# A change to a kernel

A Trainium2 kernel in raw Bass. Each change is traced through the code before it is run; then its result is given, and at the end why.

## The inputs

From the reference program:

~~~python
D_MODEL = 1024
BATCH = 1
SEQ = 256
DEPTH = 2
CHUNK = 64
RMS_EPS = 1e-6
DN_HEADS = 4
DN_DK = 128
DN_DV = 128
DN_CONV = 4
DN_QKV = 2 * DN_HEADS * DN_DK + DN_HEADS * DN_DV
DN_VAL = DN_HEADS * DN_DV
RET_HEADS = 4
RET_DK = 128
RET_DV = 128
RET_QK = RET_HEADS * RET_DK
RET_VAL = RET_HEADS * RET_DV
ROPE_BASE = 10000.0
GN_EPS = 1e-5
POOL_WINDOWS = (2, 4, 8, 16)
POOL_GROUPS = 4
POOL_GROUP = 128
POOL_WIDTH = POOL_GROUPS * POOL_GROUP
N_BRANCH = 3
D_FF = -(-8 * D_MODEL // (3 * 256)) * 256
IN_SIZES = (DN_QKV, DN_VAL, DN_HEADS, DN_HEADS, RET_QK, RET_QK, RET_VAL, RET_VAL, POOL_WIDTH, N_BRANCH * D_MODEL)
D_IN = sum(IN_SIZES)
HEAD_DIM = 64
ROPE_THETA = 10000.0
NORM_EPS = 1e-6
BLOCK = 128
A_HEADS = 6
IDX_HEADS = 8
IDX_DIM = 64
TOPK_MAX = 256
B_GROUPS = ((128, 1), (512, 4), (2048, 16))
B_HEADS_PER_GROUP = 4
B_HEADS = B_HEADS_PER_GROUP * len(B_GROUPS)
C_HEADS = 8
C_KV_HEADS = 2
C_WINDOW = 128
N_BRANCHES = 3
D_FF_2 = 4 * D_MODEL
def setup_inputs(seed=0):
    out = dict(first_inputs(seed))
    for name, value in second_inputs(seed + 1).items():
        if name != "x":
            out[name + "_2"] = value
    return out
def setup_inputs(seed=0):
    import zlib
    import numpy as np
    out = dict(_drawn_inputs(seed))
    spreads = {}
    factors = {'attn_norm_2': 3.274, 'idx_k_norm_2': 5.746, 'sinks_2': 8.0}
    for name, (base, spread) in spreads.items():
        noise = np.random.default_rng([zlib.crc32(name.encode()), seed]).standard_normal(out[name].shape)
        drawn = base * np.exp(spread * noise) if base else spread * noise
        out[name] = __import__('jax').numpy.asarray(drawn.astype(out[name].dtype))
    for name, factor in factors.items():
        out[name] = (out[name] * factor).astype(out[name].dtype)
    return out
~~~

## The kernel

This version passes the check below. Parts that the changes do not touch are left out, as marked.

~~~python
from contextlib import ExitStack
from itertools import chain
import numpy as np
import concourse.bass as bass
from concourse import mybir
F32 = mybir.dt.float32
F32R = mybir.dt.float32r
I32 = mybir.dt.int32
OP = mybir.AluOpType
AF = mybir.ActivationFunctionType
AX = mybir.AxisListType.X
P = 128
# ... lines 13 to 26 left out
    at = 0
# ... lines 28 to 66 left out
def plan():
    jobs, at = {}, [0]
    def add(name, layer, ntile, nk, ring=None, lead=False, tokens=False, chunks=None):
# ... lines 70 to 72 left out
        for m0 in range(0, ntile, 1 if tokens else 2):
            j.banks[m0] = next(ring) if ring else m0 // 2
# ... lines 75 to 78 left out
    for L in (0, 1):
# ... lines 80 to 85 left out
        jobs["mix", L] = [next(four), next(four)]
        add("gate0", L, 8, 8, four)
        add("gate1", L, 8, 8, four)
        add("wdn", L, 8, 4, four)
# ... lines 90 to 95 left out
    for L in (2, 3):
# ... lines 97 to 103 left out
        add("gate1", L, 8, 8, two)
# ... lines 105 to 128 left out
    def at(self, *name):
        return self.sem, self.value[name] if self.counted else 1
# ... lines 131 to 151 left out
def run(steps, fill):
    for n in steps:
        for _ in range(n):
            next(fill, None)
def mixers(delta, pooling):
    yield 1
    for i, n in enumerate(delta):
        yield n
        if i > 6:
            next(pooling, None)
def after_step(steps, n, prepare):
    for i, s in enumerate(steps):
        yield s
        if i == n:
            prepare()
# ... lines 167 to 185 left out
FIRST_BRANCH = ("wdn", "wa")
BRANCH_BEFORE = {"wpool": "wdn", "wret": "wpool", "wb": "wa", "wc": "wb"}
ROPES = [(0, 2, "q2a"), (2, 2, "q2a"), (4, 2, "q2a"), (6, 2, "q2a"), (8, 1, "key"), (9, 1, "q2a"), (10, 1, "q2a")]
ROPES += [(m, 2, "q2b") for m in range(11, 27, 2)]
def program(nc, ins, out):
    with ExitStack() as ctx:
# ... lines 192 to 207 left out
        a_dn, v_dn, g_dn, e_dn = (signal(n) for n in ("delta_act", "delta_dve", "delta_pool", "delta_pe"))
# ... lines 209 to 214 left out
        at = [16640]
# ... lines 216 to 274 left out
        XY = slot(12, 2)
# ... lines 276 to 310 left out
        BRANCH = {"wdn": (BR0, OD, "gate0", GT), "wpool": (BR1, PC, "gate1", XY), "wret": (BR0, OR, "gate2", GT),
                  "wa": (BR0, OO[:, 0:768], "gate0", GT), "wb": (BR0, OO[:, 768:1280], "gate1", REL), "wc": (BR2, OO[:, 1280:2304], "gate2", GT)}
# ... lines 313 to 384 left out
        def attention(index, attend):
# ... lines 386 to 388 left out
            for x in rounds:
                g = attend(x)
                next(g)
                yield 1
                if before is not None:
                    next(before)
                yield 1
                next(g)
                if before is not None:
                    next(before)
                yield 1
                if before is not None:
                    next(before, None)
# ... lines 402 to 459 left out
        def scalar(a):
# ... lines 461 to 476 left out
            def project(name, L, evac=None, hook=None):
                for chunks, done in JOBS[name, L].steps():
                    for i in chunks:
                        for s in STAGED[i]:
                            split(s)
                    if hook and len(chunks) == 2:
                        hook()
                    for m0 in done:
                        if evac:
                            a.wait_ge(*proj.at(name, L, m0))
                            evac(m0)
                    yield
# ... lines 489 to 622 left out
            def branch_high(name, L, *ready):
                nk = JOBS[name, L].nk
                a.wait_ge(*ready)
                if name == "wdn":
                    a.wait_ge(*g_ret.at("rot", L, 3))
                a.copy(BRANCH[name][0][0][:, 0:nk, :].rearrange("p k t -> p (k t)"), BRANCH[name][1]).then_inc(*a_br.up("high", name, L))
            def branch(name, L, merged=False):
                gate, dst = BRANCH[name][2:]
                def begin():
                    for j in (0, 2):
                        a.wait_ge(*v_evac.at(gate, L, 2 * j + 2))
                        d = dst[:, 512 * j:512 * j + 1024]
                        act(d, d, AF.Sigmoid).then_inc(*a_br.up("gate", name, L, j))
                begin()
                if not merged:
                    yield from project(name, L)
                    return
                for chunks, done in JOBS[name, L].steps():
                    for i in chunks:
                        for s in STAGED[i]:
                            split(s)
                    for m0 in done:
                        if m0:
                            merge(name, L, m0 // 2 - 1)
                    yield
                merge(name, L, 3)
            def merge(name, L, j):
                a.wait_ge(*gated(name, L, 2 * j))
                a.copy(FH[:, 2 * j:2 * j + 2, :], v3(pair(YY, j))).then_inc(*a_br.up("sum", L, j))
            def by_rows(name, L, settle={}):
                job = JOBS[name, L]
                for k in range(job.nchunk):
                    for i in STAGED[job.first + k]:
                        split(i)
                    if k in settle:
                        settle[k]()
            def first(L):
                norm = f"mixpre{L}"
                cw = Q("conv", L).rearrange("p (m i) -> p m i", i=4)
                U3, A3 = v3(U), v3(QKV)
                def silu(m0):
                    c = slice(m0 * T, (m0 + 2) * T)
                    a.wait_ge(*v_dn.at("conv", L, m0 + 1))
                    act(QKV[:, c], QKV[:, c], AF.Silu).then_inc(*a_dn.up("qkv", L, m0))
                    if m0 < 8:
                        a.wait_ge(*a_dn.now())
                        act(SQ[:, c], QKV[:, c], AF.Square).then_inc(*a_dn.up("sq", L, m0))
                def conv(m0):
                    a.wait_ge(*v_evac.at("qkv", L, m0))
                    for m in (m0, m0 + 1):
                        act(A3[:, m, :], U3[:, m, :], AF.Copy, scale=cw[:, m, 3:4]).then_inc(*a_dn.up("tap", L, m))
                    if m0 > 2:
                        silu(m0 - 4)
                def hook():
                    factor(norm)
                    a.wait_ge(s_small[L], 16)
                    a.copy(SW[:, :, 0:8], sm3).then_inc(*a_dn.up("SW", L))
                def rv(m0):
                    a.wait_ge(*v_norm.at("turned", norm))
                    act(RV[:, 512 * m0:512 * m0 + 512], copy_of("rv", L, m0)[:, :], AF.Copy, scale=RST[:, m0:m0 + 1]).then_inc(*a_evac.up("rv", L, m0))
                qkv = project("qkv", L, conv, hook)
                next(qkv)
                next(qkv)
                a.wait_ge(*v_dn.at("ab", L))
                dn = delta(L)
                next(dn)
                next(qkv)
                next(dn)
# ... lines 691 to 705 stand in the diff
                next(fill, None)
                a.wait_ge(*proj.at("wdn", L, 6))
                branch_high("wret", L, *v_ret.at("out", L))
                rest(fill)
                rest(branch("wret", L, merged=True))
                ln_exp()
                by_rows("wout", L)
                post_finish(f"mixpost{L}", "wout", L, f"ffnpre{L}")
                def product(i):
                    a.wait_ge(*v_ffn.at("product", L, i))
                    a.copy(FH[:, i, :], FT[:, 512 * (i % 4):512 * (i % 4) + T]).then_inc(*a_ffn.up("high", L, i))
                def ffn(m0):
                    i = m0 // 2
                    f = FT[:, 512 * (i % 4):512 * (i % 4) + 512]
                    if i:
                        product(i - 1)
                    a.wait_ge(*v_evac.at("gu", L, m0))
                    act(f[:, 0:T], f[:, 0:T], AF.Silu).then_inc(*a_ffn.up("silu", L, i))
                gu = project("gu", L, ffn, lambda: factor(f"ffnpre{L}"))
                if L == 0:
                    rest(gu)
                else:
                    for _ in range(8):
                        next(gu)
                    run(positions(), gu)
                    rest(gu)
                by_rows("down", L, {1: lambda: product(21), 3: ln_exp})
                post_finish(f"ffnpost{L}", "down", L, "mixpre1" if L == 0 else "attn2")
            def positions():
                yield 6
                for name in ("sin", "cos"):
                    yield 1
                    yield 1
                    a.wait_ge(*v_rope.at("angle", name))
                    dst = SIN if name == "sin" else COS
                    act(dst, dst, AF.Sin).then_inc(*a_rope.up(name))
            def second(L):
                norm = f"attn{L}"
                def keys():
                    a.wait_ge(*e_rope.at("half", L))
                    dst = REL[:, 256:512]
                    act(dst, bank[3][:, 0:T], AF.Ln, scale=1.0 / 64, bias=C("eps6")).then_inc(*a_rope.up("keylog", L))
                    a.wait_ge(*a_rope.now())
                    act(dst, dst, AF.Exp, scale=-0.5).then_inc(*a_rope.up("keyunit", L))
                def key(m0):
                    if m0 == 8:
                        a.wait_ge(*v_rope.at("key", L))
                        act(REL[:, 0:T], QF[:, 8 * T:9 * T], AF.Square).then_inc(*a_rope.up("keysquare", L))
                    if m0 == 10:
                        keys()
                def v_first(m0):
                    a.wait_ge(*v_norm.at("turned", norm))
                    act(VT[:, 960 * m0:960 * m0 + 512], copy_of("v2a", L, m0)[:, :], AF.Copy, scale=RST[:, m0:m0 + 1]).then_inc(*a_evac.up("v2a", L, m0))
                def v_second(m0):
                    b, r = copy_of("v2b", L, m0), RST[:, m0:m0 + 1]
                    act(VT[:, 960 * m0 + 512:960 * m0 + 960], b[:, 0:448], AF.Copy, scale=r)
                    act(IW[:, 8 * m0:8 * m0 + 8], b[:, 448:456], AF.Copy, scale=r).then_inc(*a_evac.up("v2b", L, m0))
                rest(project("q2a", L, key, lambda: factor(norm)))
                rest(project("v2a", L, v_first))
                rest(project("v2b", L, v_second))
                def index(half):
                    nk = 128 * (half + 1)
                    per = 512 // nk
                    rel = REL[:, 0:8 * nk].rearrange("p (c n t) -> p c n t", c=2, t=nk)
                    if half:
                        a.wait_ge(*v_att.at("score", L, 0))
                    for c in range(2):
                        for k in range(4 // per):
# ... lines 774 to 803 left out
                fill = chain(project("q2b", L), project("gate0", L),
                             after_step(project("gate1", L), 5, lambda: branch_high("wa", L, *a_att.at("OO", L, 1))),
                             branch("wa", L),
                             after_step(project("gate2", L), 5, lambda: wb_high()),
                             branch("wb", L))
                def wb_high():
                    a.wait_ge(*proj.at("wa", L, 6))
                    branch_high("wb", L, *a_att.at("OO", L, 5))
                run(attention(index, attend), fill)
                branch_high("wc", L, *a_att.at("OO", L, 9))
                rest(fill)
# ... lines 815 to 866 left out
        def vector(v):
# ... lines 868 to 877 left out
            def project(name, L, evac=None, hook=None):
                for chunks, done in JOBS[name, L].steps():
                    for i in chunks:
                        for s in STAGED[i]:
                            split(s)
                    if hook and len(chunks) == 2:
                        hook()
                    for m0 in done:
                        if evac:
                            evac(m0)
                    yield
            def bank_of(name, L, m0):
                return bank[JOBS[name, L].banks[m0]]
            def scaled(name, L, dst):
                def evac(m0):
                    v.wait_ge(*proj.at(name, L, m0))
                    tt(v3(dst[:, m0 * T:(m0 + 2) * T]), v3(bank_of(name, L, m0)), wide(RSB[:, :], 1, 2), OP.mult).then_inc(*v_evac.up(name, L, m0))
                return evac
# ... lines 896 to 1068 left out
            def branch_low(name, L):
                nk = JOBS[name, L].nk
                (h, lo), src = BRANCH[name][:2]
                v.wait_ge(*a_br.at("high", name, L))
                tt(lo[:, 0:nk, :].rearrange("p k t -> p (k t)"), src, h[:, 0:nk, :].rearrange("p k t -> p (k t)").bitcast(F32),
                   OP.subtract).then_inc(*v_br.up("low", name, L))
            def branch(name, L, merged=False):
                gate = BRANCH[name][3]
                def evac(m0):
                    c, b = slice(m0 * T, (m0 + 2) * T), bank_of(name, L, m0)
                    if m0 % 4 == 0:
                        v.wait_ge(*a_br.at("gate", name, L, m0 // 2))
                    v.wait_ge(*proj.at(name, L, m0))
                    if name in FIRST_BRANCH:
                        tt(YY[:, c], b[:, :], gate[:, c], OP.mult).then_inc(*v_evac.up(name, L, m0))
                        return
                    tt(gate[:, c], b[:, :], gate[:, c], OP.mult).then_inc(*v_evac.up(name, L, m0))
                    if m0 == 6:
                        v.wait_ge(*v_evac.now())
                        v.wait_ge(*gated(BRANCH_BEFORE[name], L, m0))
                        tt(YY[:, c], YY[:, c], gate[:, c], OP.add).then_inc(*v_br.up("sum", name, L, m0))
                    if merged and m0:
                        merge(L, m0 // 2 - 1)
                yield from project(name, L, evac)
                if merged:
                    merge(L, 3)
            def merge(L, j):
                v.wait_ge(*a_br.at("sum", L, j))
                tt(FL[:, 2 * j:2 * j + 2, :], v3(pair(YY, j)), FH[:, 2 * j:2 * j + 2, :].bitcast(F32), OP.subtract).then_inc(*v_br.up("merged", L, j))
            def by_rows(name, L, settle={}):
                job = JOBS[name, L]
                for k in range(job.nchunk):
                    for i in STAGED[job.first + k]:
                        split(i)
                    if k in settle:
                        settle[k]()
            def first(L):
                norm = f"mixpre{L}"
                cw = Q("conv", L).rearrange("p (m i) -> p m i", i=4)
                U3, A3 = v3(U), v3(QKV)
                def conv(m0):
                    scaled("qkv", L, U)(m0)
                    if m0:
                        taps(m0 - 2)
                def taps(m0):
                    for m in (m0, m0 + 1):
                        v.wait_ge(*a_dn.at("tap", L, m))
                        for j in range(1, 4):
                            x = stt(A3[:, m, j:T], U3[:, m, 0:T - j], cw[:, m, 3 - j:4 - j], A3[:, m, j:T], OP.mult, OP.add)
                            if j < 3:
                                x.then_inc(*v_dn.up())
                                v.wait_ge(*v_dn.now())
                        x.then_inc(*v_dn.up("conv", L, m))
                def hook():
                    factor(norm)
                    v.wait_ge(*a_dn.at("SW", L))
                    tt(SW[:, :, 8:16], sm3, SW[:, :, 0:8].bitcast(F32), OP.subtract).then_inc(*v_dn.up("SW", L))
                qkv = project("qkv", L, conv, hook)
                next(qkv)
                next(qkv)
                two = bank[1][:, 0:32].rearrange("p (s c) -> p s c", s=2)
                v.wait_ge(*e_dn.at("ab", L))
                v.tensor_copy(tmp2, two[:, :, 8:16]).then_inc(*v_dn.up())
                v.wait_ge(*v_dn.now())
                tt(AB2, two[:, :, 0:8], tmp2, OP.add).then_inc(*v_dn.up("absum", L))
                v.wait_ge(*v_dn.now())
                v.wait_ge(*v_norm.at("turned", norm))
                tt(AB2, AB2, wide(RST[:, :], 2, 8), OP.mult).then_inc(*v_dn.up("ab", L))
                v.wait_ge(*v_dn.now())
                dn = delta(L)
                next(dn)
                next(qkv)
                next(dn)
# ... lines 1142 to 1148 stand in the diff
                def gate2(m0):
                    if m0 == 0:
                        v.wait_ge(*v_evac.at("wdn", L, 6))
                    scaled("gate2", L, GT)(m0)
                def gate0(m0):
                    if m0 == 0:
                        v.wait_ge(s_swap[2], 32 * (L + 1))
                        v.wait_ge(s_swap[3], 32 * (L + 1))
                    scaled("gate0", L, GT)(m0)
                def rqk(m0):
                    j = m0 // 2
                    if j == 0:
                        tt(COSR, C("cos"), RSB[:, :], OP.mult).then_inc(*v_ret.up())
                        tt(SINR, C("sin"), RSB[:, :], OP.mult).then_inc(*v_ret.up())
                        v.wait_ge(*v_ret.now())
                    if j > 1:
                        v.wait_ge(s_swap[j - 2], 32 * (L + 1))
                    v.wait_ge(*proj.at("rqk", L, m0))
                    b = v3(bank_of("rqk", L, m0))
                    tt(v3(pair(TS, j % 2)), b, wide(SINR, 1, 2), OP.mult).then_inc(*v_ret.up("sin", L, j))
                    tt(v3(pair(RQK, j)), b, wide(COSR, 1, 2), OP.mult).then_inc(*v_evac.up("rqk", L, m0))
                def wdn():
                    v.wait_ge(*a_pool.at("out", L, 1))
# ... lines 1172 to 1181 stand in the diff
                next(fill, None)
                branch_low("wret", L)
                rest(fill)
                rest(branch("wret", L, merged=True))
                by_rows("wout", L)
                post_finish(f"mixpost{L}", "wout", L, f"ffnpre{L}")
                def f_(i):
                    return FT[:, 512 * (i % 4):512 * (i % 4) + 512]
                def ffn_low(i):
                    v.wait_ge(*a_ffn.at("high", L, i))
                    tt(FL[:, i, :], f_(i)[:, 0:T], FH[:, i, :].bitcast(F32), OP.subtract).then_inc(*v_ffn.up("low", L, i))
                def product(i):
                    v.wait_ge(*a_ffn.at("silu", L, i))
                    tt(f_(i)[:, 0:T], f_(i)[:, 0:T], f_(i)[:, T:2 * T], OP.mult).then_inc(*v_ffn.up("product", L, i))
                def ffn(m0):
                    i = m0 // 2
                    v.wait_ge(*proj.at("gu", L, m0))
                    tt(v3(f_(i)), v3(bank_of("gu", L, m0)), wide(RSB[:, :], 1, 2), OP.mult).then_inc(*v_evac.up("gu", L, m0))
                    if i > 1:
                        ffn_low(i - 2)
                    if i:
                        product(i - 1)
                gu = project("gu", L, ffn, lambda: factor(f"ffnpre{L}"))
                if L == 1:
                    for _ in range(8):
                        next(gu)
                    run(positions(), gu)
                rest(gu)
                by_rows("down", L, {0: lambda: ffn_low(20), 1: lambda: product(21), 2: lambda: ffn_low(21)})
                post_finish(f"ffnpost{L}", "down", L, "mixpre1" if L == 0 else "attn2")
            def positions():
                ang, n = ROPE[:, 0:256], ROPE[:, 256:512]
                yield 4
                v.wait_ge(s_pos, 16)
                v.tensor_copy(ang, POS[:, 0:T]).then_inc(*v_rope.up())
                v.wait_ge(*v_rope.now())
                v.wait_ge(s_c2, 16)
                ts(ang, ang, C2("inv"), None, OP.mult).then_inc(*v_rope.up())
                v.wait_ge(*v_rope.now())
                big, two_pi = 12582912.0, 2.0 * np.pi
                c2, c3 = SPLIT_PI
                for name, dst, turn in (("sin", SIN, 0.0), ("cos", COS, 0.25)):
                    ts(n, ang, 1.0 / two_pi, turn, OP.mult, OP.add).then_inc(*v_rope.up())
                    v.wait_ge(*v_rope.now())
                    ts(n, n, big, None, OP.add).then_inc(*v_rope.up())
                    v.wait_ge(*v_rope.now())
                    ts(n, n, big, None, OP.subtract).then_inc(*v_rope.up())
                    v.wait_ge(*v_rope.now())
                    yield 1
                    stt(dst, n, -6.28125, ang, OP.mult, OP.add).then_inc(*v_rope.up())
                    v.wait_ge(*v_rope.now())
                    stt(dst, n, -c2, dst, OP.mult, OP.add).then_inc(*v_rope.up())
                    v.wait_ge(*v_rope.now())
                    stt(dst, n, -c3, dst, OP.mult, OP.add).then_inc(*v_rope.up())
                    v.wait_ge(*v_rope.now())
                    yield 1
                    if turn:
                        ts(dst, dst, float(np.float32(np.pi / 2)), None, OP.add).then_inc(*v_rope.up())
                        v.wait_ge(*v_rope.now())
                    ts(dst, dst, 3.1415925, -3.1415925, OP.min, OP.max).then_inc(*v_rope.up("angle", name))
            def second(L):
                norm = f"attn{L}"
                def tables():
                    factor(norm)
                    v.wait_ge(*a_rope.at("cos"))
                    tt(COSN, COS, RSB[:, :], OP.mult).then_inc(*v_rope.up())
                    tt(SINN, SIN, RSB[:, :], OP.mult).then_inc(*v_rope.up("tables", L))
                    v.wait_ge(*v_rope.now())
# ... lines 1250 to 1275 left out
                rest(after_step(project("v2a", L), 0, key))
# ... lines 1277 to 1349 left out
                def gate2(m0):
                    if m0 == 0:
                        v.wait_ge(*v_evac.at("wa", L, 6))
                    scaled("gate2", L, GT)(m0)
                fill = chain(project("q2b", L, q2b),
                             project("gate0", L, scaled("gate0", L, GT)),
                             after_step(project("gate1", L, scaled("gate1", L, REL)), 5, lambda: branch_low("wa", L)),
                             branch("wa", L),
                             after_step(project("gate2", L, gate2), 5, lambda: branch_low("wb", L)),
                             branch("wb", L))
                run(attention(index, attend), fill)
                branch_low("wc", L)
                rest(fill)
# ... lines 1363 to 1408 left out
        def gpsimd(g):
# ... lines 1410 to 1415 left out
            def project(name, L, evac=None):
                for chunks, done in JOBS[name, L].steps():
                    for i in chunks:
                        for s in STAGED[i]:
                            split(s)
                    for m0 in done:
                        if evac:
                            evac(m0)
                    yield
# ... lines 1425 to 1452 left out
                yield 2
            def pooling(L):
                PU3, A3, B3 = v3(PU), v3(PA), v3(PB)
                def copy(dst, src):
                    g.tensor_copy(dst, src).then_inc(*g_pool.up())
                    g.wait_ge(*g_pool.now())
                def op(dst, x, y, o):
                    tt(dst, x, y, o).then_inc(*g_pool.up())
                    g.wait_ge(*g_pool.now())
                g.wait_ge(*v_evac.at("pu", L, 2))
                copy(A3, PU3)
                yield
                op(A3[:, :, 1:T], PU3[:, :, 1:T], PU3[:, :, 0:T - 1], OP.add)
                yield
                copy(B3, A3)
                op(B3[:, 1:4, 2:T], A3[:, 1:4, 2:T], A3[:, 1:4, 0:T - 2], OP.add)
                yield
                copy(A3[:, 2:4, :], B3[:, 2:4, :])
                op(A3[:, 2:4, 4:T], B3[:, 2:4, 4:T], B3[:, 2:4, 0:T - 4], OP.add)
                yield
                copy(B3[:, 2:4, :], A3[:, 2:4, :])
                op(B3[:, 3:4, 8:T], A3[:, 3:4, 8:T], A3[:, 3:4, 0:T - 8], OP.add)
                yield
                op(B3[:, :, 0:16], B3[:, :, 0:16], v3(C("cnt"), 16), OP.mult)
                op(B3[:, :, 16:T], B3[:, :, 16:T], wide(C("cntw"), 2, T - 16), OP.mult)
                yield
                tt(PB[:, :], PB[:, :], PU[:, :], OP.subtract).then_inc(*g_pool.up("means", L))
                for _ in range(5):
                    yield
            def retention(L):
                g.wait_ge(*e_ret.at("S", L, 1))
                for h in range(4):
                    q = v3(RQ, 64)[:, 4 * h:4 * h + 4, :]
                    x = tt(q, q, wide(C("xi")[:, 64 * h:64 * h + 64], 1, 4), OP.mult)
                x.then_inc(*g_ret.up("q", L))
                yield 2
                for n in range(3):
                    yield 1
                yield 2
                yield 2
                yield 1
            def branch(name, L):
                gate = BRANCH[name][3]
                def evac(m0):
                    if name not in FIRST_BRANCH and m0 < 6:
                        c = slice(m0 * T, (m0 + 2) * T)
                        g.wait_ge(*v_evac.at(name, L, m0))
                        g.wait_ge(*gated(BRANCH_BEFORE[name], L, m0))
                        tt(YY[:, c], YY[:, c], gate[:, c], OP.add).then_inc(*g_br.up("sum", name, L, m0))
                yield from project(name, L, evac)
            def by_rows(name, L):
                job = JOBS[name, L]
                for k in range(job.nchunk):
                    for i in STAGED[job.first + k]:
                        split(i)
            def first(L):
                qkv = project("qkv", L)
                next(qkv)
                next(qkv)
                dn = delta(L)
                next(dn)
                rest(qkv)
                if L == 0:
                    g.wait_ge(s_c1, 16)
                def rotated(m0):
                    for j in (m0, m0 + 1):
                        g.wait_ge(s_swap[j], 32 * (L + 1))
                        g.wait_ge(*v_evac.at("rqk", L, 2 * j))
# ... lines 1521 to 1526 stand in the diff
                rest(branch("wret", L))
                by_rows("wout", L)
                all_squares(f"ffnpre{L}")
                rest(project("gu", L))
                by_rows("down", L)
                all_squares("mixpre1" if L == 0 else "attn2")
            def second(L):
                def rope(r):
                    m, n, kind = ROPES[r]
                    f = QF[:, m * T:(m + n) * T]
                    g.wait_ge(*swapped(L, r))
                    g.wait_ge(*(v_rope.at("keyed", L) if kind == "key" else v_evac.at(kind, L, (m - (11 if kind == "q2b" else 0)) // 2 * 2)))
                    tt(f, f, products(r)[1], OP.add).then_inc(*g_rope.up("add", L, r))
                def q2a(m0):
                    if m0 > 2:
                        rope(m0 // 2 - 2)
                def q2b(m0):
                    if m0 > 2:
                        rope(5 + m0 // 2)
                rest(project("q2a", L, q2a))
                rest(project("v2a", L))
                rest(after_step(after_step(after_step(project("v2b", L), 0, lambda: rope(4)), 1, lambda: rope(5)), 2, lambda: rope(6)))
                def index(half):
                    for _ in range(6):
                        yield 1
                def attend(x):
                    for _ in range(4):
                        yield
                fill = chain(project("q2b", L, q2b),
                             after_step(after_step(project("gate0", L), 0, lambda: rope(13)), 2, lambda: rope(14)),
                             project("gate1", L), branch("wa", L),
                             project("gate2", L), branch("wb", L))
                run(attention(index, attend), fill)
                rest(fill)
                rest(branch("wc", L))
                by_rows("wo", L)
                all_squares(f"mlp{L}")
                rest(project("up", L))
                by_rows("down", L)
                if L == 2:
                    all_squares("attn3")
            for j in range(4):
                squares("mixpre0", j)
            g.wait_ge(s_head, 16)
            first(0)
            first(1)
            g.wait_ge(s_c2, 16)
            second(2)
            second(3)
        def tensor(e):
            emptied = [None] * 8
            def fresh(b, then):
                if emptied[b]:
                    e.wait_ge(*emptied[b])
                emptied[b] = then
            def mm(ps, x, y, start, stop, skip=False):
                return e.matmul(ps, x, y, start=start, stop=stop, skip_group_check=skip)
            def mm3(ps, i, at, xh, xl, start, stop, skip=False):
                wh, wl = whi[:, i % RING, at:at + 128], wlo[:, i % RING, at:at + 128]
                mm(ps, wh, xh, start, False, skip)
                mm(ps, wh, xl, False, False, skip)
                return mm(ps, wl, xh, False, stop, skip)
            def leaves(name, L, m0):
                if name == "wo":
                    return v_norm.at("added", f"mlp{L}", m0 // 2)
                if name == "down":
                    return v_norm.at("added", "attn3" if L == 2 else "last", m0 // 2)
                return (a_evac if name in ON_ACT else v_evac).at(name, L, m0)
# ... lines 1595 to 1878 left out
                fresh2(0, lambda j: a_ret.at("KZ", L, j))
                turned(e_ret, ("KT", L), RK, 0)
                fresh2(2, lambda j: v_ret.at("ST", L, j))
                for j in range(2):
                    for b in range(4 * j, 4 * j + 4):
                        x = mm(bank[2 + j][:, 128 * (b % 4):128 * (b % 4) + 128], block(RK, b), block(RQ, b), True, True)
                    x.then_inc(*e_ret.up("S", L, j))
                yield 2
                e.wait_ge(*a_ret.at("KZ", L, 1))
                e.wait_ge(*a_evac.at("rv", L, 1))
                for n in range(3):
                    half, r = n // 2, slice(64 * (n % 2), 64 * (n % 2) + 64)
                    fresh(n % 2, v_ret.at("R", L, n))
                    for h in range(4):
                        x = mm(bank[n % 2][:, 128 * h:128 * h + 128], KZ[r, 256 * h + 128 * half:256 * h + 128 * half + 128],
                               RV[r, 512 * half + 128 * h:512 * half + 128 * h + 128], True, True)
                    x.then_inc(*e_ret.up("kv", L, n))
                    yield 1
                e.wait_ge(*v_ret.at("R", L, 2))
                e.wait_ge(*g_ret.at("q", L))
                fresh2(2, lambda j: a_ret.at("OR", L, j))
                for b in range(8):
                    h, half = b // 2, b % 2
                    o = bank[2 + b // 4][:, 128 * (b % 4):128 * (b % 4) + 128]
                    mm(o, RV[:, 512 * half + 128 * h:512 * half + 128 * h + 128], block(ST, b), True, False, True)
                    for q in range(2):
                        n = 2 * half + q
                        if n:
                            x = mm(o[:, 64 * q:64 * q + 64], rr(n, h), RQ[:, 256 * h + 64 * n:256 * h + 64 * n + 64], False, q == 1, True)
                x.then_inc(*e_ret.up("o", L))
                yield 2
                for j in range(2):
                    e.wait_ge(*a_ret.at("OR", L, j))
                    fresh(j, v_ret.at("centred", L, j))
                    mm(bank[j][:, :], C("ones"), pair(OR, j), True, True).then_inc(*e_ret.up("mean", L, j))
                yield 2
                e.wait_ge(*a_ret.at("square", L))
                for j in range(2):
                    fresh(j, a_ret.at("log", L, j))
                    mm(bank[j][:, :], C("ones"), pair(O2, j), True, True).then_inc(*e_ret.up("var", L, j))
                yield 1
            def branch(name, L):
                h, lo = BRANCH[name][0]
                yield from project(name, L, h, lo, lambda j: v_br.at("low", name, L))
            def first(L):
                norm = f"mixpre{L}"
                h = hh, hl, stream_ready(norm)
                def sums():
                    if L == 0:
                        e.wait_ge(s_head, 16)
                    norm_sum(norm)
                qkv = project("qkv", L, *h, sums)
                next(qkv)
                next(qkv)
                e.wait_ge(*v_dn.at("SW", L))
                fresh(1, v_dn.at("absum", L))
                for s in range(2):
                    for k in range(8):
                        mm(bank[1][:, 16 * s:16 * s + 16], hh[:, k, 128 * s:128 * s + 128], SW[:, k, :], k == 0, False, True)
                        x = mm(bank[1][:, 16 * s:16 * s + 8], hl[:, k, 128 * s:128 * s + 128], SW[:, k, 0:8], False, k == 7, True)
                x.then_inc(*e_dn.up("ab", L))
                dn = delta(L)
                next(dn)
                rest(qkv)
                if L == 0:
                    e.wait_ge(s_c1, 16)
                    e.wait_ge(s_small[0], 16)
                else:
# ... lines 1947 to 1952 stand in the diff
                rest(branch("wret", L))
                tokens("wout", L, lambda k: v_br.at("merged", L, k // 2), f"mixpost{L}", f"ffnpre{L}")
                norm = f"ffnpre{L}"
                rest(project("gu", L, hh, hl, stream_ready(norm), lambda: norm_sum(norm)))
                tokens("down", L, lambda k: v_ffn.at("low", L, k), f"ffnpost{L}", "mixpre1" if L == 0 else "attn2")
            def second(L):
                norm = f"attn{L}"
                h = hh, hl, stream_ready(norm)
                def key(m0):
                    if m0 == 10:
                        e.wait_ge(*a_rope.at("keysquare", L))
                        fresh(3, a_rope.at("keylog", L))
                        mm(bank[3][:, 0:T], C2("half"), REL[:, 0:T], True, True).then_inc(*e_rope.up("half", L))
                rest(project("q2a", L, *h, lambda: norm_sum(norm), key))
                rest(by_token("v2a", L))
                rest(by_token("v2b", L))
                def index(half):
                    nk = 128 * (half + 1)
                    per = 512 // nk
                    qs = slice(128 * half, 128 * half + 128)
                    e.wait_ge(*g_rope.at("add", L, 6))
                    for c in range(2):
                        r = slice(64 * c, 64 * c + 64)
                        for k in range(4 // per):
                            fresh(2 * c + k, a_att.at("rel", L, half, c, k))
                            for j in range(k * per, k * per + per):
                                x = mm(bank[2 * c + k][:, nk * (j % per):nk * (j % per) + nk], QF3[r, 4 + j, qs], QF3[r, 8, 0:nk], True, True)
                            x.then_inc(*e_att.up("index", L, half, c, k))
                    for _ in range(6):
                        yield 1
                def attend(x):
                    t, nk = x.turn, x.nk
                    qs = slice(128 * x.half, 128 * x.half + 128)
                    if t == 2:
                        e.wait_ge(*g_rope.at("add", L, 12))
                    if t == 6:
                        e.wait_ge(*g_rope.at("add", L, 14))
                    for q, (b, c0, heads) in enumerate(x.plan):
                        if c0:
                            e.wait_ge(*e_att.at("scores", L, t, 0))
                        else:
                            fresh(b, v_att.at("masked", L, t, 3 if len(x.plan) == 4 and q == 0 else q))
                        for m, (c, i) in enumerate(heads):
                            r = slice(64 * c, 64 * c + 64)
                            o = mm(bank[b][:, c0 + nk * m:c0 + nk * m + nk], QF3[r, x.query(i), qs], QF3[r, x.key(i), 0:nk], True, True)
                        o.then_inc(*e_att.up("scores", L, t, q))
                    yield
                    yield
                    e.wait_ge(*a_att.at("exp", L, t))
                    for q, (b, c0, heads) in enumerate(x.spread):
                        fresh(b, a_att.at("PT", L, t, q))
                        for u, (kb, j) in enumerate(heads):
                            o = e.transpose(bank[b][:, 128 * u:128 * u + 128], x.grid()[:, j % 2, j // 2, 128 * kb:128 * kb + 128], C("eye"))
                        o.then_inc(*e_att.up("turned", L, t, q))
                    yield
                    if t == 0:
                        e.wait_ge(*a_evac.at("v2b", L, 1))
                    e.wait_ge(*a_att.at("PT", L, t, len(x.spread) - 1))
                    fresh(5, v_att.at("out", L, t))
                    heads = [(0, c) for c in range(2)] if x.joint else [(i, c) for i in range(x.n) for c in range(2)]
                    for q, (i0, c) in enumerate(heads):
                        terms = [(i, kb) for i in (range(x.n) if x.joint else [i0]) for kb in range(x.half + 1)]
                        for u, (i, kb) in enumerate(terms):
                            p = 768 * kb + 128 * (2 * i + c)
                            o = mm(bank[5][:, 64 * q:64 * q + 64], PT[:, p:p + 128], x.values(kb, i, c), u == 0, u == len(terms) - 1)
                    o.then_inc(*e_att.up("values", L, t))
                    yield
                    e.wait_ge(*v_att.at("out", L, t))
# ... lines 2021 to 2024 left out
                fill = chain(project("q2b", L, *h), project("gate0", L, *h), project("gate1", L, *h), branch("wa", L),
                             project("gate2", L, *h), branch("wb", L))
                run(attention(index, attend), fill)
                rest(fill)
# ... lines 2029 to 2121 left out
def pack(order, inputs):
# ... lines 2123 to 2135 left out
    def make(name, l):
# ... lines 2137 to 2140 left out
        if name in ("gate0", "gate1", "gate2"):
# ... lines 2142 to 2146 left out
        direct = dict(wdn="w_branch_dn", wpool="w_branch_pool", wret="w_branch_ret", wout="w_out", wa="w_a_2", wb="w_b_2", wc="w_c_2",
# ... lines 2148 to 2228 left out
~~~

## The check

Each version is built for the chip and then run in the instruction-level simulator with its race detector on. The run must end, and the outputs must be finite and agree with the reference within bounds. A version can fail by a data race, a semaphore race, a deadlock, NaN or inf, wrong values, a read of memory that it has not written, or a refusal by the build. The simulator fills memory that was never written with NaN and refuses most reads of bytes that still belong to an earlier tile.

## Change 1, to the kernel above

~~~diff
--- before.py
+++ after.py
@@ -691,15 +691,17 @@
                 next(qkv)
                 next(dn)
                 rest(qkv)
-                silu(8)
-                silu(10)
                 if L == 0:
                     a.wait_ge(s_c1, 16)
                 fill = chain(project("pu", L), project("z", L), project("rqk", L), project("rv", L, rv), project("rg", L), project("gate0", L),
-                             after_step(project("gate1", L), 3, lambda: branch_high("wdn", L, *v_dn.at("out", L))),
+                             after_step(project("gate1", L), 5, lambda: branch_high("wdn", L, *v_dn.at("out", L))),
                              branch("wdn", L),
                              late(lambda: branch_high("wpool", L, *a_pool.at("out", L, 1)), project("gate2", L)),
                              branch("wpool", L))
+                next(fill)
+                silu(8)
+                next(fill)
+                silu(10)
                 run(mixers(dn, pooling(L)), fill)
                 run(retention(L), fill)
                 next(fill, None)
@@ -1142,7 +1144,6 @@
                 next(qkv)
                 next(dn)
                 rest(qkv)
-                taps(10)
                 if L == 0:
                     v.wait_ge(s_c1, 16)
                 v.wait_ge(s_lev[L], 16)
@@ -1172,10 +1173,13 @@
                     yield from branch("wdn", L)
                 fill = chain(project("pu", L, scaled("pu", L, PU)), project("z", L, scaled("z", L, Z)), project("rqk", L, rqk), project("rv", L),
                              project("rg", L, scaled("rg", L, RG)), project("gate0", L, gate0),
-                             after_step(project("gate1", L, scaled("gate1", L, XY)), 3, lambda: branch_low("wdn", L)),
+                             after_step(project("gate1", L, scaled("gate1", L, XY)), 5, lambda: branch_low("wdn", L)),
                              wdn(),
                              late(lambda: branch_low("wpool", L), project("gate2", L, gate2)),
                              branch("wpool", L))
+                next(fill)
+                taps(10)
+                next(fill)
                 run(mixers(dn, pooling(L)), fill)
                 run(retention(L), fill)
                 next(fill, None)
@@ -1521,6 +1525,8 @@
                         tt(pair(RQK, j), pair(RQK, j), pair(TW, j), OP.add).then_inc(*g_ret.up("rot", L, j))
                 fill = chain(*(project(n, L) for n in ("pu", "z", "rqk", "rv")), project("rg", L, rotated), project("gate0", L), project("gate1", L), branch("wdn", L),
                              project("gate2", L), branch("wpool", L))
+                next(fill)
+                next(fill)
                 run(mixers(dn, pooling(L)), fill)
                 run(retention(L), fill)
                 rest(fill)
@@ -1947,6 +1953,8 @@
                     e.wait_ge(s_small[1], 16)
                 fill = chain(project("pu", L, *h), project("z", L, *h), project("rqk", L, *h), by_token("rv", L), project("rg", L, *h),
                              project("gate0", L, *h), project("gate1", L, *h), branch("wdn", L), project("gate2", L, *h), branch("wpool", L))
+                next(fill)
+                next(fill)
                 run(mixers(dn, pooling(L)), fill)
                 run(retention(L), fill)
                 rest(fill)
~~~

### Trace

1. The hunks, in order.
 - ACT: `silu(8)` and `silu(10)` move from before `fill` to after its first and second pulls. They touch QKV, `a_dn` and `v_dn` "conv". The `branch_high("wdn")` hook moves from step 3 to 5 of gate1.
 - DVE: `taps(10)` moves from before `fill` to after its first pull (U, QKV, `v_dn`). The `branch_low("wdn")` hook moves from 3 to 5, and a second pull is added.
 - GpSimd and PE: two `next(fill)` each, before `run(mixers(...))`.

2. Do the engines stay in step? ACT, DVE, GpSimd and PE each gain exactly two pulls, all before `mixers`. Each chain begins with "pu", so every engine takes the same two steps of the job. Later fill work shifts two steps earlier against delta and retention on all four engines alike. Dependencies from fill to fill keep their order.

3. Can ACT and DVE wait in a circle around the moved calls? ACT runs step 0 (splits), `silu(8)`, step 1 (splits), `silu(10)`.
 - `silu(8)` waits for `v_dn.at("conv", L, 9)`. DVE's `conv(10)` runs `taps(8)` inside qkv, covering m=8 and 9, so this comes before the fill.
 - `silu(10)` waits for conv 11, from `taps(10)`, which DVE issues after its step 0.
 - `taps(10)` waits for taps 10 and 11, which ACT issued in `conv(10)` during `rest(qkv)`.
 - If pu tile pair 0 finishes in step 0, DVE waits for `proj pu 0`. That needs ACT's splits of its chunks, which precede `silu(8)`.
 - If it finishes in step 1, ACT's splits of its chunks precede `silu(10)`.
 No printed edge closes a cycle.

4. Are the moved convolution operations still ordered? `taps(10)` uses `v.wait_ge(*v_dn.now())` between dependent additions, and its last instruction increments "conv". `silu(10)` waits on that before its in-place Silu. For m0=8 and 10, `if m0 < 8` is false, so there is no SQ write. Delta's remaining part begins in `run` after both calls. The values used by `at` come from the named `up` entries, so issue order among unlike names carries no hard-coded count.

5. Does writing PU before `taps(10)` destroy U columns 10 and 11? `scaled("pu", L, PU)` may write PU pair 0 in DVE's first pull, if that step completes a pair. The slots of PU and U and the body of `steps()` are left out. No printed line makes them overlap, so no fault can be claimed.

6. Does step 5 of gate1 exist? The job in layers 0 and 1 is `add("gate1", L, 8, 8, four)`; in layers 2 and 3 it is `add("gate1", L, 8, 8, two)`. Only the bank ring differs. The later layers already use `after_step(project("gate1", L), 5, ...)`, and `branch("wa")` needs that hook's result, so index 5 must be reached there. With the same tile and K counts the hook is reached here too, and both ACT and DVE moved it.

7. Does the earlier fill meet a delta result too soon? With two pulls ahead, old gate1 step 3 and new step 5 stand at the same point against delta: step 5-2=3. So the wait on `v_dn.at("out", L)` and DVE's dependent wait on "high" do not move relative to delta.

8. DVE's `wdn()` waits for `a_pool.at("out", L, 1)` and now arrives two steps earlier. It still follows gate1 step 5, the point matching the old hook, by which delta's output had to be issued. GpSimd's pooling carries five trailing empty yields, so its real work ends well before its last pulls. ACT's pooling lines and the delta yield counts are left out; the printed lines leave slack and show no inversion.

9. XY is written by gate1 two steps earlier against delta. `XY = slot(12, 2)` may share bytes with other slots, but the delta buffers are not printed. GT is guarded by waits on `s_swap[2]` and `s_swap[3]`, and the gate2 write by `v_evac.at("wdn", L, 6)`. These waits name events and are independent of the yield count.

10. PE banks: `fresh` waits on the recorded consumer of the previous use in program order, so the earlier pu matmuls still wait for evacuation. Which ring pu draws from is left out. If a consumer lay in a later delta segment a circle would form, but no printed line shows that. After retention, ACT's `a.wait_ge(*proj.at("wdn", L, 6))` still protects BR0 before `branch_high("wret")`.

11. Balance: the shift is uniform and the one hook that depends on delta is compensated. The riskiest access is the new `silu(10)` on QKV against the moved `taps(10)`, closed by `a.wait_ge(*v_dn.at("conv", L, m0 + 1))`. The remaining risk is aliasing of PU or XY through unprinted slots. The forecast is a pass.

Verdict before the run: it passes the check (chance of passing: 68 in 100).

### Result

The version passed the check. It also gave the right result on a Trainium2 chip.

## Why change 1 passed

A near version deadlocked:

~~~text
DeadlockException: Deadlock detected!
simulate(): machine quiescent with 24 timeline(s) still parked — deadlock:
  core 0 I-1742: parked on SemWait { wait: SyncWait { sync_type: semaphore, id: 138, ant_name: Some("delta_dve"), wait_mode: sem_ge_imm, wait_value: Some(104), wait_reg: None }, receive_overhead_ns: 4 }
  core 0 I-198: parked on SemWait { wait: SyncWait { sync_type: semaphore, id: 129, ant_name: Some("wlo_pool"), wait_mode: sem_ge_imm, wait_value: Some(1), wait_reg: None }, receive_overhead_ns: 0 }
[cut]
~~~

From that version to this one:

~~~diff
--- before.py
+++ after.py
@@ -695,5 +695,5 @@
                     a.wait_ge(s_c1, 16)
                 fill = chain(project("pu", L), project("z", L), project("rqk", L), project("rv", L, rv), project("rg", L), project("gate0", L),
-                             after_step(project("gate1", L), 3, lambda: branch_high("wdn", L, *v_dn.at("out", L))),
+                             after_step(project("gate1", L), 5, lambda: branch_high("wdn", L, *v_dn.at("out", L))),
                              branch("wdn", L),
                              late(lambda: branch_high("wpool", L, *a_pool.at("out", L, 1)), project("gate2", L)),
@@ -1174,5 +1174,5 @@
                 fill = chain(project("pu", L, scaled("pu", L, PU)), project("z", L, scaled("z", L, Z)), project("rqk", L, rqk), project("rv", L),
                              project("rg", L, scaled("rg", L, RG)), project("gate0", L, gate0),
-                             after_step(project("gate1", L, scaled("gate1", L, XY)), 3, lambda: branch_low("wdn", L)),
+                             after_step(project("gate1", L, scaled("gate1", L, XY)), 5, lambda: branch_low("wdn", L)),
                              wdn(),
                              late(lambda: branch_low("wpool", L), project("gate2", L, gate2)),
~~~

The change pulls two steps of `fill` before `run(mixers(dn, pooling(L)), fill)`, so everything in `fill` meets delta two pulls sooner. The fragile place is the `gate1` hook: ACT's `branch_high("wdn", L, *v_dn.at("out", L))` blocks until DVE has finished delta's "out", and DVE's `branch_low` blocks on `v.wait_ge(*a_br.at("high", name, L))`. Both queues are in order. If the hook runs before the delta work that leads to "out" has been issued, that work stands behind the waits.

In the passing version the hook index moves from 3 to 5 in `after_step`. The two extra pulls cancel, 5 - 2 = 3, so the hook meets delta where it did before. The moved `silu` and `taps` calls still precede `mixers`.

The near version has the same pulls but index 3, two pulls too early. It stopped with a wait on `delta_dve` at 104. I-1742 is likely ACT's wait for "out", and DVE is likely held on "high" before it could issue "out"; the message names neither engine. The parked `wlo_pool` wait is likely a follower. The deciding rule, that work behind a blocking wait cannot satisfy it, comes from the code's order and the Trainium skill's strict FIFO for ScalarE and VectorE.

The trace in hindsight. The forecast was right. Step 7 decided it: the two pulls and the move from 3 to 5 cancel, and the near version, which differs only in those two hook lines, deadlocked. Step 6 rested on the left-out `steps()`, inferring from the later layers that index 5 is reached. Steps 5, 9 and 10 left the slots of PU and XY and the bank ring open, and step 8 left delta's yields and ACT's pooling lines open; the passing run, with its race detector, shows no fault from them in the simulator. Step 7 named the wait on "high" as dependent but did not spell out the ACT and DVE circle that an unmoved hook would make.

To carry over. When steps of a fill generator are pulled before the loop that interleaves it with another generator, recount every hook in the fill that waits on that other generator, on each engine, and shift its index by the same number of pulls where the work it waits for would otherwise be issued after the hook. Here only the `wdn` hook was shifted; the `wpool` hook, which waits on `a_pool`, was left as it was and the version passed.
